# Transformer layer: recurrent, stick-breaking and memory branches, then a gated feed-forward

A Trainium2 kernel in Tile, and a series of changes to it. Each change is traced through the code, then its result is given.

The kernel runs one layer over 1024 tokens of width 1024, and most fp32 weights and activations are split into a high and a low part and multiplied in three passes, as in `mm3`. `stage2` walks sixteen chunks of 64 tokens for four head pairs, forming the products A, W, Y and S in PSUM, with Vector and Scalar copies between them and a state `U` carried from chunk to chunk. `out_proj` adds the residual, normalises and transposes into `raw0` and `raw1`, its `sums` combines those blocks, and `up_phase` runs seven products per weight block. Tiles come from pools in which each tag has a fixed number of slots, and the framework derives the waits from the tile accesses. `pinned` additionally holds an instruction in program order while `self.pin` is set.

## The inputs

The reference program's inputs, by name, type and shape:

~~~text
x: float32 [1, 1024, 1024]
mem: float32 [1, 256, 1024]
norm1_g: float32 [1, 1024]
w_in: float32 [1, 1024, 6912]
shift_mu: float32 [1, 1792]
decay_w0: float32 [1, 512]
decay_w2: float32 [1, 64, 512]
iclr_a0: float32 [1, 512]
iclr_a2: float32 [1, 64, 512]
gate_g2: float32 [1, 128, 512]
k_k: float32 [1, 512]
k_a: float32 [1, 512]
r_k: float32 [1, 8, 64]
lnx_g: float32 [1, 512]
lnx_b: float32 [1, 512]
vres_v0: float32 [0, 512]
vres_v1: float32 [0, 512, 32]
vres_v2: float32 [0, 32, 512]
sb_q_norm_g: float32 [1, 64]
sb_k_norm_g: float32 [1, 64]
mem_norm_g: float32 [1, 1024]
w_mem_kv: float32 [1, 1024, 1024]
mem_q_norm_g: float32 [1, 128]
mem_k_norm_g: float32 [1, 128]
w_branch: float32 [1, 3, 512, 1024]
w_out: float32 [1, 1024, 1024]
norm2_g: float32 [1, 1024]
w_up: float32 [1, 1024, 5632]
conv_w: float32 [1, 3, 5632]
conv_b: float32 [1, 5632]
w_down: float32 [1, 2816, 1024]
~~~

## The kernel

This version passes the check below. Parts that the changes do not touch are left out, as marked.

~~~python
import itertools
import math
from contextlib import ExitStack
import numpy as np
import concourse.bass as bass
import concourse.tile as tile
from concourse import mybir
from concourse._compat import with_exitstack
F32 = mybir.dt.float32
F32R = mybir.dt.float32r
BF16 = mybir.dt.bfloat16
AF = mybir.ActivationFunctionType
ALU = mybir.AluOpType
AX = mybir.AxisListType
T = 1024
D = 1024
C = 64
NC = T // C
NG = NC // 2
FF = 2816
NF = FF // 128
MEM = 256
SBD = 64
OFF = 19.4
EXPM = math.exp(-0.5)
PCOLS = {}
# ... lines 27 to 34 left out
NPAR = _n
KON = {}
# ... lines 37 to 40 left out
NKON = _n
class Trunk:
    def __init__(self, ctx, tc, I, out):
        self.ctx, self.tc, self.nc, self.I, self.out = ctx, tc, tc.nc, I, out
        self.uid = 0
        self.pin = False
    def nm(self, s):
        self.uid += 1
        return f"{s}_{self.uid}"
    def t4(self, tag="w4", dt=F32, n=1024):
        pool = self.pool_a if tag in ("A", "it") else self.pool_w
        return pool.tile([128, n], dt, name=self.nm(tag), tag=tag, bufs=self.bufs_w[tag])
    def ps(self, tag="g"):
        return self.pool_ps.tile([128, 512], F32, name=self.nm(tag), tag=tag, bufs=self.bufs_p[tag])
    def small(self, tag, shape, dt=F32, bufs=2):
        return self.pool_s.tile(shape, dt, name=self.nm(tag), tag=tag, bufs=bufs)
    def par(self, name, i=0, n=1):
        o, _ = PCOLS[name]
        return self.params[:, o + i : o + i + n]
    def load_w(self, src):
        raw = self.pool_wt.tile([128, 1024], F32, name=self.nm("wr"), tag="wr", bufs=2)
        self.nc.sync.dma_start(raw, src)
        return raw
    def split_raw(self, raw, hi, lo):
        self.nc.scalar.activation(hi, raw, AF.Copy)
        self.nc.gpsimd.tensor_tensor(lo, raw, hi.bitcast(F32), ALU.subtract)
        return hi, lo
    def split_w(self, src):
        raw = self.load_w(src)
        hi = self.pool_wt.tile([128, 1024], F32R, name=self.nm("wh"), tag="wh", bufs=2)
        lo = self.pool_wt.tile([128, 1024], F32R, name=self.nm("wl"), tag="wl", bufs=2)
        return self.split_raw(raw, hi, lo)
    def mm3(self, outs, w, x, first, last):
        for pi, (a, b) in enumerate(((0, 0), (0, 1), (1, 0))):
            for h, o in enumerate(outs):
                self.mmul(o, w[a], x[b][h], start=(first and pi == 0), stop=(last and pi == 2))
    def proj(self, src):
        w = self.split_w(src)
        out = [self.ps("mm"), self.ps("mm")]
        for k in range(8):
            ks = slice(k * 128, (k + 1) * 128)
            self.mm3(out, [a[:, ks] for a in w], self.xin(k), k == 0, k == 7)
        return out
    def transpose(self, out, in_):
        n = in_.shape[0]
        self.pinned(self.nc.tensor.transpose(out, in_, self.ident[:n, :n]))
    def pinned(self, ins):
        if self.pin:
            self.tc.keep_in_program_order(ins)
    def mmul(self, *a, **k):
        self.pinned(self.nc.tensor.matmul(*a, **k))
    def colsum(self, out, sq, ones, start=True, stop=True):
        for q in (0, 64):
            self.mmul(out[q : q + 64], sq[:, q : q + 64], ones, start=start, stop=stop)
    def setup(self):
        nc, tc = self.nc, self.tc
        E = self.ctx.enter_context
        self.pool_c = E(tc.tile_pool(name="const", bufs=1))
        self.bufs_p = {"mm": 4, "g": 4}
        self.pool_ps = E(tc.tile_pool(name="psum", bufs=4, space=bass.MemoryType.PSUM))
        self.pool_d = E(tc.tile_pool(name="dram", bufs=1, space=bass.MemoryType.DRAM))
        self.pool_wt = E(tc.tile_pool(name="weights", bufs=2))
        self.pool_s = E(tc.tile_pool(name="small", bufs=2))
        self.kon = self.pool_c.tile([128, NKON], F32, name="kon")
        self.params = self.pool_c.tile([128, NPAR], F32, name="params")
        nc.sync.dma_start(self.params, self.I["params"])
        def kon(n):
            o, w = KON[n]
            return self.kon[:, o : o + w]
        self.ident, self.blk, self.ones = kon("ident"), kon("blk"), kon("ones")
        self.mm_mask, self.ind = kon("mm"), kon("ind")
        self.scr = self.pool_d.tile([4, NG, 128, 1024], F32, name="scr")
        self.mad = self.pool_d.tile([128, 64, 64], F32, name="mad")
        self.vd = self.pool_d.tile([2, 2, NG, 64, 4, 64], F32, name="vd")
        self.td = self.pool_d.tile([2, NG, 2, 64, 2, 128], F32, name="td")
        self.yd = self.pool_d.tile([3, 4, 128, 1024], F32, name="yd")
        self.mrd = self.pool_d.tile([8, 128, 1024], F32, name="mrd")
        self.gsd = self.pool_d.tile([3, 8, 128, 1024], F32, name="gsd")
        self.x2d = self.pool_d.tile([8, 128, 1024], F32, name="x2d")
        self.vmd = self.pool_d.tile([128, 1024], F32, name="vmd")
        self.vsd = self.pool_d.tile([T + 1, 512], F32, name="vsd")
        self.actd = self.pool_d.tile([NF // 2, 7, 128, 512], F32, name="actd")
        self.ggd = self.pool_d.tile([4, 2, 128, 1024], F32, name="ggd")
    def consts(self):
        nc = self.nc
        self.half = self.pool_c.tile([128, 16], F32, name="half")
        nc.vector.memset(self.half, -0.5)
        self.offs = self.pool_c.tile([128, 2], F32, name="offs")
        nc.vector.memset(self.offs[:, 0:1], OFF)
        nc.vector.memset(self.offs[:, 1:2], -OFF)
        self.omm = self.pool_c.tile([128, 14], F32, name="omm")
        nc.vector.tensor_scalar(self.omm, self.par("mu", 0, 14), -1.0, 1.0, ALU.mult, ALU.add)
        self.omka = self.pool_c.tile([128, 4], F32, name="omka")
        nc.vector.tensor_scalar(self.omka, self.par("k_a", 0, 4), -1.0, 1.0, ALU.mult, ALU.add)
    def rsqrt(self, out, ss, n, scale, eps):
        nc = self.nc
        t = self.small("rs", [128, 16])
        nc.vector.tensor_scalar(t[:, :n], ss, scale, eps, ALU.mult, ALU.add)
        nc.gpsimd.tensor_tensor(out, t[:, :n], self.half[:, :n], ALU.pow)
    def startup(self):
# ... lines 141 to 143 left out
        for k in range(8):
# ... lines 145 to 148 left out
            hi = self.pool_x.tile([128, 1024], F32R, name=f"xhi{k}")
            lo = self.pool_x.tile([128, 1024], F32R, name=f"xlo{k}")
# ... lines 151 to 154 left out
            if k < 6 and k % 2 == 0:
                if k < 4:
                    hi = self.pool_wt.tile([128, 1024], F32R, name=self.nm("wh"), tag="wh", bufs=2)
                    lo = self.pool_wt.tile([128, 1024], F32R, name=self.nm("wl"), tag="wl", bufs=2)
# ... lines 159 to 186 left out
    def row_norm(self, sq):
# ... lines 188 to 192 left out
        self.rsc = self.pool_c.tile([128, 8], F32, name="rsc")
        self.rsqrt(self.rsc, pst[:, :8], 8, 1.0 / D, 1e-6)
        self.rscn = self.pool_c.tile([128, 8], F32, name="rscn")
        nc.vector.tensor_scalar(self.rscn, self.rsc, -1.0, None, ALU.mult)
        self.rsc2 = self.pool_c.tile([128, 32], F32, name="rsc2")[:, :8]
        nc.vector.tensor_tensor(self.rsc2, self.rsc, self.rsc, ALU.mult)
        self.rbc = self.pool_x.tile([128, 1024], F32, name="rbc")
# ... lines 200 to 202 left out
    def row_spread(self):
        for h, pt in enumerate(self.bcast_heads(self.rex)):
            self.nc.scalar.activation(self.rbc[:, h * 512 : (h + 1) * 512], pt, AF.Copy)
    def shifted(self, ti, tag, pp=None):
        nc = self.nc
        pp = pp or self.proj(self.I["w_in"][ti])
# ... lines 209 to 232 left out
    def head_ss(self, sq):
        nc = self.nc
        pst = self.ps("g")
        for j in range(8):
            self.colsum(pst[:, 2 * j : 2 * j + 2], sq[:, j * 128 : (j + 1) * 128], self.ind)
        return pst[:, :16]
    def c8(self, x):
        return x.rearrange("p (c s) -> p c s", c=8)
    def spill(self, p, h, o, src, eng):
        eng.dma_start(
            self.scr[p, h * 4 : h * 4 + 4, :, o : o + 256].rearrange("g q c -> q g c"),
            src[:, :1024].rearrange("q (g c) -> q g c", g=4),
        )
# ... lines 246 to 259 left out
    def settle(self):
        self.marks.update(self.fresh)
        self.fresh.clear()
    def rwkv_prep(self, p, krv, need):
# ... lines 264 to 279 left out
        P = self.t4("qk")
# ... lines 281 to 328 left out
        def chain(h):
# ... lines 330 to 340 left out
            return bk, ra
        def gram(h, f, bk, ra):
            mt = self.t4("at")
            mt4 = mt.rearrange("p (c h t) -> p c h t", c=4, h=2)
# ... lines 345 to 360 left out
        def decayed(h, bk):
            bp = self.t4("it")
            nc.gpsimd.tensor_tensor(
                self.c8(bp), self.c8(bk), pc[:, h * 8 : h * 8 + 8].unsqueeze(2).to_broadcast([128, 8, 128]), ALU.mult)
            return bp
# ... lines 366 to 406 left out
    def inverse(self):
        nc = self.nc
        X = self.inst
        for s in range(1, 63):
            n = 63 - s
            tmp = self.t4("it")
            tv = tmp[:, : s * n].rearrange("p (j t) -> p j t", j=s)
            self.pinned(nc.vector.tensor_tensor(tv, X[:, 0:s, s : s + 1].to_broadcast([128, s, n]), X[:, s : s + 1, s + 1 : 64].to_broadcast([128, s, n]), ALU.mult))
            yield
            self.pinned(nc.vector.tensor_tensor(X[:, 0:s, s + 1 : 64], X[:, 0:s, s + 1 : 64], tv, ALU.add))
            yield
        nc.vector.memset(X.rearrange("p s t -> p (s t)")[:, 0 : 64 * 64 : 65], 1.0)
        for p in range(4):
            for h2 in range(2):
                for cc in range(2):
                    i0 = p * 32 + h2 * 16 + cc
                    nc.gpsimd.dma_start(self.td[p // 2, :, h2, :, p % 2, cc * 64 : cc * 64 + 64], X[i0 : i0 + 15 : 2])
                    for _ in range(3):
                        yield
    def stage2(self):
        nc = self.nc
        self.y = [self.t4("qk") for _ in range(4)]
        uv = self.t4("ys", n=512).rearrange("p (u c) -> p u c", u=8)
        U, v1s = [uv[:, p] for p in range(4)], [uv[:, 4 + p] for p in range(4)]
        nc.gpsimd.memset(uv[:, 0:4], 0.0)
        hq = [slice(0, 64), slice(64, 128)]
        heads = [(p, h2) for p in range(4) for h2 in range(2)]
        A, Y, W, S = (slice(o, o + 64) for o in range(0, 256, 64))
        Ls, VTs = {}, {}
        norm = iter(())
        def load(g, p, what="LV"):
            if "L" in what:
                last = (g * 4 + p) % 8 == 7
                Ls[g, p] = self.t4("it", n=1080)[:, :1024] if last else self.t4("at")
                nc.sync.dma_start(Ls[g, p], self.scr[p, g])
            if "V" in what and p % 2 == 0:
                V2 = self.t4("qk")
                for h2 in range(2):
                    nc.sync.dma_start(V2[hq[h2], h2 * 256 : h2 * 256 + 256], self.vd[p // 2, h2, g].rearrange("s c i -> s (c i)"))
                nc.sync.dma_start(V2[:, 512:768], self.td[p // 2, g].rearrange("h s p i -> (h s) (p i)"))
                for i in range(2):
                    VTs[g, p + i] = [V2[:, h2 * 256 + i * 128 : h2 * 256 + i * 128 + 128] for h2 in range(2)], V2[:, 512 + i * 128 : 640 + i * 128]
        for p in range(4):
            load(0, p, "L")
        yield
        for p in range(0, 4, 2):
            load(0, p, "V")
        yield
        for p in range(4):
            load(1, p)
        yield
        for c in range(NC):
            g, cc = c // 2, c % 2
            us = []
            for p in range(4):
                L, (V, TT) = Ls[g, p], VTs[g, p]
                us.append((
                    U[p], L[:, cc * 128 : (cc + 1) * 128], L[:, 256 + cc * 128 : 256 + (cc + 1) * 128],
                    L[:, 512 + cc * 256 : 512 + (cc + 1) * 256], [v[:, cc * 64 : (cc + 1) * 64] for v in V],
                    TT[:, cc * 64 : (cc + 1) * 64], v1s[p], self.ps("g")))
            def state(o, rs):
                for p, h2 in heads if c else ():
                    Up, ra, _, _, _, _, _, pb = us[p]
                    q = hq[h2]
                    self.mmul(pb[q, o], ra[q, rs], Up[q], start=True, stop=False)
            state(A, Y)
            for p, h2 in heads:
                _, _, _, M, wv, _, v1, pb = us[p]
                self.mmul(pb[hq[h2], A], M[hq[h2], h2 * 128 + 64 : h2 * 128 + 128], wv[h2][hq[h2]], start=(c == 0), stop=True)
                if h2 == 1:
                    nc.vector.tensor_copy(v1, pb[:, A])
            yield
            next(norm, None)
            for p, h2 in heads:
                _, _, _, _, wv, tt, v1, pb = us[p]
                self.mmul(pb[hq[1 - h2], W], tt[hq[h2]], v1[hq[h2]], start=True, stop=True)
                if h2 == 1:
                    for q, w in zip(hq, wv[::-1]):
                        nc.scalar.activation(w[q], pb[q, W], AF.Copy)
            yield
            next(norm, None)
            state(Y, A)
            for p, (Up, ra, bt, M, wv, tt, v1, pb) in enumerate(us):
                for h2, q in enumerate(hq):
                    self.mmul(pb[q, Y], M[:, h2 * 128 : h2 * 128 + 64], wv[h2], start=(c == 0), stop=True)
                if c < NC - 1:
                    for h2, q in enumerate(hq):
                        self.mmul(pb[q, S], bt[:, q], wv[h2], start=True, stop=True)
                    nc.vector.scalar_tensor_tensor(Up, Up, self.pc[p][:, c : c + 1], pb[:, S], ALU.mult, ALU.add)
                for h2, q in enumerate(hq):
                    nc.scalar.activation(self.y[p][cc * 64 : cc * 64 + 64, g * 128 + h2 * 64 : g * 128 + h2 * 64 + 64], pb[q, Y], AF.Copy)
            if cc and g + 2 < NG:
                for p in range(4):
                    load(g + 2, p)
            yield
            next(norm, None)
            if c % 4 == 3:
                for _ in norm:
                    pass
                norm = self.norm_quarter(c // 4)
        for _ in norm:
            next(norm, None)
            yield
    def norm_quarter(self, i):
        nc = self.nc
        nm, vs = self.small("hn", [128, 16]), self.small("hn", [128, 16])
        ys = [y[:, i * 256 : (i + 1) * 256] for y in self.y]
        for p, y in enumerate(ys):
            nc.vector.tensor_reduce(nm[:, p * 4 : p * 4 + 4], y.rearrange("p (g i) -> p g i", i=64), AX.X, ALU.add)
        nc.vector.tensor_scalar(nm, nm, -1.0 / 64, None, ALU.mult)
        yield
        groups = [[(y[:, j * 64 : (j + 1) * 64], p * 4 + j) for j in range(4)] for p, y in enumerate(ys)]
        for gs in groups:
            for y, j in gs:
                junk = self.small("jk", [128, 64], bufs=1)
                nc.scalar.activation(junk, y, AF.Square, bias=nm[:, j : j + 1], accum_out=vs[:, j : j + 1])
            yield
        rs = self.small("hf", [128, 16], bufs=4)
        self.rsqrt(rs, vs, 16, 1.0 / 64, 64e-5)
        yield
        for gs in groups:
            for y, j in gs:
                nc.vector.tensor_scalar(y, y, nm[:, j : j + 1], rs[:, j : j + 1], ALU.add, ALU.mult)
            yield
# ... lines 531 to 550 left out
    def load_gg(self, p):
        gg, bg = self.t4("at"), self.t4("at")
        self.nc.sync.dma_start(gg, self.ggd[p, 0])
        self.nc.sync.dma_start(bg, self.ggd[p, 1])
        return gg, bg
# ... lines 556 to 564 left out
            def mm(kk, j):
                k = kt * 2 + kk
                w = slice(kk * 512, (kk + 1) * 512)
                js = slice((jg * 4 + j) * 128, (jg * 4 + j + 1) * 128)
                for pi, (a, b) in enumerate(((self.xhi, hi), (self.xlo, hi), (self.xhi, lo))):
                    self.mmul(out[jg][j], a[k][:, js], b[:, w], start=(k == 0 and pi == 0), stop=(k == 7 and pi == 2))
# ... lines 571 to 602 left out
    def spread_last(self):
# ... lines 604 to 609 left out
        nc.vector.tensor_copy(self.vlast, pt[:, :32])
    def head_norm(self, pst, nh, width, fold, neg=None):
        nc = self.nc
        n = 8 * nh
# ... lines 614 to 623 left out
        return f
    def proj_item(self, src, fin, hook={}):
        w = self.split_w(src)
        yield
# ... lines 628 to 639 left out
    def close_gates(self):
        while self.open_gates:
            self.open_gates.pop(0)()
    def stream(self, items):
        gens = [i for i in items if not callable(i)]
        started = [0]
        def start(n):
            while started[0] <= min(n, len(gens) - 1):
                next(gens[started[0]])
                started[0] += 1
        n = 0
        for it in items:
# ... lines 652 to 654 left out
            else:
                start(n + 1)
                n += 1
                yield from it
    def gate_item(self, b, d, hook={}, keep=None):
        nc = self.nc
        def fin(pp):
# ... lines 662 to 665 left out
            def close():
                nc.scalar.activation(g, g, AF.Sigmoid)
                if keep is None:
                    nc.scalar.dma_start(self.gsd[b, d], g)
                else:
                    keep["g", d] = g
            self.open_gates.append(close)
        return self.proj_item(self.I["w_in"][30 + b * 8 + d], fin, hook)
    def sb_qk(self, p, out):
# ... lines 675 to 677 left out
        def k_fin(pp):
            kr, sq = self.t4(), self.t4()
            for h in range(2):
                nc.scalar.activation(kr[:, h * 512 : (h + 1) * 512], pp[h], AF.Copy)
            nc.scalar.activation(sq, kr, AF.Square)
            st["k"] = sq, kr
        def k_ss():
            st["ex"] = self.expand_heads(self.head_norm(self.head_ss(st["k"][0]), 2, SBD, 1.0))
        def k_bc():
            kr = st["k"][1]
            bc = self.bcast_heads(st["ex"])
            for h in range(2):
                hs = slice(h * 512, (h + 1) * 512)
                nc.vector.scalar_tensor_tensor(kr[:, hs], kr[:, hs], self.par("sbk"), bc[h], ALU.mult, ALU.mult)
            st["K"] = [], []
        def k_split(i):
            kr = st["k"][1]
            K, KL = st["K"]
# ... lines 696 to 702 left out
        def q_fin(pp):
            qr, sq = self.t4(), self.t4()
            for h in range(2):
                nc.scalar.activation(qr[:, h * 512 : (h + 1) * 512], pp[h], AF.Copy)
            nc.scalar.activation(sq, qr, AF.Square)
            st["q"] = sq, qr
        def q_split(i):
            qr = st["q"][1]
            st.setdefault("S", []).append(self.t4("qk", F32R))
            S = st["S"][i]
# ... lines 713 to 718 left out
        def q_ss():
            nf = self.small("nf", [128, 16])
            st["f"] = self.head_norm(self.head_ss(st["q"][0]), 2, SBD, SBD ** -0.5, nf)
# ... lines 722 to 725 left out
    def sb_attn(self, qk, need):
# ... lines 727 to 729 left out
        def front(u):
# ... lines 731 to 733 left out
            W = (b + 1) * 128
# ... lines 735 to 744 left out
        def weigh(u):
            W = (units[u][3] + 1) * 128
            sn = st[u]
            self.pinned(nc.vector.tensor_tensor_scan(sn[:, :W][:, ::-1], sn[:, :W][:, ::-1], self.smask[:, 1024 - W :][:, ::-1], 1.0, ALU.mult, ALU.max))
        def mid(u):
            b = units[u][3]
            W = (b + 1) * 128
# ... lines 752 to 800 left out
    def mem_kv(self):
        nc = self.nc
        mhi, mlo, sqs, st = [], [], [], {}
        def prep():
# ... lines 805 to 816 left out
            sqs.append(sq)
        def ss():
            pst = self.ps("g")
            for j in range(2):
# ... lines 821 to 828 left out
        def mx(t, k, cs):
            o = (k % 4) * 256
            return t[k // 4][:, o + cs.start : o + cs.stop]
# ... lines 832 to 902 left out
    def mem_q(self, h, out, hook):
        nc = self.nc
        st = []
        def fin(pp):
# ... lines 907 to 913 left out
            st.extend((sq, qhi, qlo))
        def ss():
            sq, qhi, qlo = st
            pst = self.ps("g")
            for j in range(8):
                self.colsum(pst[:, j : j + 1], sq[:, j * 128 : (j + 1) * 128], self.ones[:, 0:1])
            out.extend((qhi, qlo, self.head_norm(pst, 1, 128, 128 ** -0.5)))
# ... lines 921 to 978 left out
    def split_y(self, ys, last=False):
# ... lines 980 to 982 left out
        else:
            hi = self.pool_a.tile([128, 4, 1024], F32R, name=self.nm("yhi"), tag="inst")
# ... lines 985 to 992 left out
    def load_y(self, b):
        ys = []
        for k in range(4):
            y = self.t4("w4")
            self.nc.sync.dma_start(y, self.yd[b, k])
            ys.append(y)
        return self.split_y(ys)
    def branch_mm(self, d, w, y, out, k):
        ks = slice(k * 256 + (d % 2) * 128, k * 256 + (d % 2) * 128 + 128)
        self.mm3(out, [a[:, ks] for a in w], [[y[k][i][:, h * 512 : (h + 1) * 512] for h in range(2)] for i in range(2)], k == 0, k == 3)
    def branch_item(self, b, d, st, first):
        nc = self.nc
        if d % 2 == 0:
# ... lines 1006 to 1027 left out
        yield
    def branch(self, b, first):
        st = {}
        def load():
            st["y"] = self.load_y(b)
        items = []
# ... lines 1034 to 1038 left out
    def load_wo(self, k):
        slots = ["qk"] * 8 + ["at"] * 6 + ["it", "sp"]
        hl = [self.pool_l.tile([128, 1024], F32R, name="wo_sp", tag="sp", bufs=1) if s == "sp" else self.t4(s, F32R) for s in slots[2 * k : 2 * k + 2]]
        self.wo.append(self.split_raw(self.load_w(self.I["w_out"][k]), *hl))
    def branch_last(self):
# ... lines 1044 to 1046 left out
        mg = lambda name, shape: self.pool_l.tile(shape, F32R, name=name, tag="l4")
# ... lines 1048 to 1078 left out
    def out_proj(self):
# ... lines 1080 to 1083 left out
        raw0 = self.pool_a.tile([128, 8, 512], F32, name="raw0", tag="inst")
        raw1 = [self.t4("A").rearrange("p (k t) -> p k t", k=2) for _ in range(4)]
        def mm(tts, hooks={}):
            pp = [[self.ps("mm"), self.ps("mm")] for _ in tts]
            for k in range(8):
                for tt, o in zip(tts, pp):
                    if tt < 4:
                        w = [self.mg0[i][k // 2][:, k % 2, tt * 128 : (tt + 1) * 128] for i in range(2)]
                    else:
                        w = [self.mg1[i][tt // 2 - 2][k // 4][:, k % 4, (tt % 2) * 128 : (tt % 2 + 1) * 128] for i in range(2)]
                    self.mm3(o, w,
                             [[wo[k][i][:, n * 512 : (n + 1) * 512] for n in range(2)] for i in range(2)], k == 0, k == 7)
                for tt in hooks.get(k, ()):
                    late(tt)
            return pp
        def norm(tt, pp):
            x = self.t4()
            sq = self.t4() if tt < 7 else self.pool_l.tile([128, 1024], F32, name="sq7", tag="sp", bufs=1)
            nc.sync.dma_start(x, self.I["x"][tt * 128 : (tt + 1) * 128, :])
            ss = self.small("ss2", [128, 2])
            for n in range(2):
                ns = slice(n * 512, (n + 1) * 512)
                nc.vector.tensor_tensor(x[:, ns], pp[n], x[:, ns], ALU.add)
                nc.scalar.activation(sq[:, ns], x[:, ns], AF.Square, accum_out=ss[:, n : n + 1])
            nc.scalar.dma_start(self.x2d[tt], x)
            rs = self.small("rs2", [128, 1])
            nc.vector.tensor_tensor(rs, ss[:, 0:1], ss[:, 1:2], ALU.add)
            self.rsqrt(rs, rs, 1, 1.0 / D, 1e-6)
            nc.scalar.activation(sq, x, AF.Copy, scale=rs)
            return sq
        def spread(tt, sq):
            tl = slice((tt % 4) * 128, (tt % 4 + 1) * 128)
            for kb in range(2):
                pt = self.ps("g")
                for kk in range(4):
                    k = kb * 4 + kk
                    self.transpose(pt[:, kk * 128 : (kk + 1) * 128], sq[:, k * 128 : (k + 1) * 128])
                for kk in range(4):
                    k = kb * 4 + kk
                    dst = raw0[:, k, tl] if tt < 4 else raw1[k // 2][:, k % 2, tl]
                    src = pt[:, kk * 128 : (kk + 1) * 128]
                    if kk < 2:
                        nc.scalar.activation(dst, src, AF.Copy, scale=self.par("g2", k))
                    else:
                        nc.vector.tensor_scalar(dst, src, self.par("g2", k), None, ALU.mult)
        def halves(j):
            return [raw0[:, 2 * j : 2 * j + 2], raw0[:, 4 + 2 * j : 6 + 2 * j], raw1[j], raw1[2 + j]]
        def sums(t0, t1):
            ts = slice(t0, t1)
            for j in range(2):
                b11, b21, b12, b22 = (x[:, :, ts] for x in halves(j))
                nc.vector.tensor_tensor(b11, b12, b11, ALU.subtract)
                nc.vector.tensor_tensor(t2[j][:, :, ts], b22, b11, ALU.subtract)
            for j in range(2):
                b11, b21, b12, b22 = (x[:, :, ts] for x in halves(j))
                nc.vector.tensor_tensor(b12, b22, b12, ALU.subtract)
                nc.vector.tensor_tensor(b21, t2[j][:, :, ts], b21, ALU.subtract)
        def split(name, src, eng, ts=slice(0, 512)):
            for j in range(2):
                hi, lo = self.B[name][0][j][:, :, ts], self.B[name][1][j][:, :, ts]
                nc.scalar.activation(hi, src[j][:, :, ts], AF.Copy)
                self.pinned(eng.tensor_tensor(lo, src[j][:, :, ts], hi.bitcast(F32), ALU.subtract))
        def operand(name, pool, tag, **kw):
            self.B[name] = [[pool.tile([128, 2, 512], F32R, name=f"B{name}_{i}_{j}", tag=tag, **kw) for j in range(2)] for i in range(2)]
        def late(tt):
            spread(tt, sqs.pop(tt))
            if tt == 3:
                for i in (0, 1):
                    operand(("11", "21")[i], self.pool_l, "l4")
                    split(("11", "21")[i], [halves(j)[i] for j in range(2)], nc.gpsimd)
            elif tt == 5:
                sums(0, 256)
            elif tt > 5:
                sums(128 * tt - 512, 128 * tt - 384)
        self.B, sqs = {}, {}
        t2 = [self.pool_wt.tile([128, 2, 512], F32, name=self.nm("t2"), tag="wr", bufs=2) for _ in range(2)]
        self.early = []
        l4 = lambda name, dt: self.pool_l.tile([128, 1024], dt, name=self.nm(name), tag="l4")
        def weights(m, tag):
            w = self.t4(tag)
            nc.sync.dma_start(w, self.I["w_up"][m])
            hi, lo = (self.pool_wt.tile([128, 1024], F32R, name=self.nm(t), tag=t, bufs=2) for t in ("wh", "wl"))
            self.early.append(self.split_raw(w, hi, lo))
            return w
        def weight_sums(w1):
            w2, s = l4("wsec", F32), l4("wsum", F32)
            nc.sync.dma_start(w2, self.I["w_up"][1])
            nc.gpsimd.tensor_tensor(s[:, :512], w2[:, :512], w2[:, 512:], ALU.add)
            nc.gpsimd.tensor_tensor(s[:, 512:], s[:, :512], w1[:, :512], ALU.subtract)
            self.early.append(self.split_raw(s, l4("wsh", F32R), l4("wsl", F32R)))
            nc.gpsimd.tensor_tensor(w2[:, :512], w1[:, :512], w2[:, :512], ALU.subtract)
            nc.gpsimd.tensor_tensor(s[:, 512:], w1[:, 512:], s[:, 512:], ALU.subtract)
            self.early += [w2, s]
        first = mm((0, 1))
        w1 = weights(0, "at")
        for tt in range(2):
            sqs[tt] = norm(tt, first[tt])
        for tt in range(2, 8):
            pp = mm((tt,), {3: (0,), 6: (1,)} if tt == 2 else {4: (tt - 1,)})[0]
            if tt == 5:
                weight_sums(w1)
            if tt == 7:
                weights(NF, "qk")
            sqs[tt] = norm(tt, pp)
        return [halves(j) for j in range(2)], t2, operand, split, late
    def r4(self, tag="r4", dt=F32, n=1024):
        return self.pool_r.tile([128, n], dt, name=self.nm(tag), tag=tag, bufs=self.bufs_r[tag])
    def up_phase(self, raws, t2, operand, split, late):
        nc = self.nc
        old, new = slice(0, 384), slice(384, 512)
        operand("T2", self.pool_r, "T2", bufs=4)
        operand("T1", self.pool_l, "l4")
        operand("T3", self.pool_r, "T3", bufs=4)
        operand("22", self.pool_r, "T22", bufs=4)
        src = {"T2": t2, "T1": [h[0] for h in raws], "T3": [h[2] for h in raws], "22": [h[3] for h in raws], "T4": [h[1] for h in raws]}
        inst = self.pool_a.tile([128, 8, 512], F32, name="gall", tag="inst")
        g_all, sa = inst[:, 0:4], inst[:, 4:8]
        side = {1: "11", 2: "21", 3: "22", 4: "T4", 5: "T1", 6: "T2", 7: "T3"}
        pairs = [(o + 2 * f, f, o > 0) for f in range(NF // 2) for o in (0, NF)]
        W, st = {}, {}
        def load(n):
            if n < len(pairs):
                tag, m = ("rw", pairs[n][0]) if n % 2 == 0 else ("wr", pairs[n][0])
                pool = self.pool_r if n % 2 == 0 else self.pool_wt
                W[n] = [pool.tile([128, 1024], F32, name=self.nm(tag), tag=tag, bufs=2) for _ in range(2)]
                for i in range(2):
                    nc.sync.dma_start(W[n][i], self.I["w_up"][m + i])
        def hl(src, pool, tags, n=1024):
            hi, lo = (pool.tile([128, n], F32R, name=self.nm(t), tag=t, bufs=16 if t == "l4" else 2) for t in tags)
            nc.scalar.activation(hi, src, AF.Copy)
            nc.gpsimd.tensor_tensor(lo, src, hi.bitcast(F32), ALU.subtract)
            return hi, lo
        L, R = slice(0, 512), slice(512, 1024)
        def prep1(n):
            w = self.early[4 * n] if n < 2 else hl(W[n][0], self.pool_wt, ("wh", "wl"))
            st[n, 1], st[n, 2] = [[x[:, c] for x in w] for c in (L, R)]
        def prep2(n):
            if n == 0:
                w = self.early[1]
            else:
                w1, w2 = W[n]
                s = self.t4("it")
                st[n, "s"] = s
                nc.gpsimd.tensor_tensor(s[:, L], w2[:, L], w2[:, R], ALU.add)
                nc.gpsimd.tensor_tensor(s[:, R], s[:, L], w1[:, L], ALU.subtract)
                w = hl(s, self.pool_l, ("l4", "l4"))
            st[n, 5], st[n, 6] = [[x[:, c] for x in w] for c in (L, R)]
        def prep3(n):
            if n == 0:
                w2, s4 = self.early[2], self.early[3][:, R]
            else:
                w1, w2 = W.pop(n)
                s = st.pop((n, "s"))
                s4 = self.pool_r.tile([128, 552], F32, name=self.nm("s4"), tag="s4", bufs=1)[:, :512]
                nc.gpsimd.tensor_tensor(w2[:, L], w1[:, L], w2[:, L], ALU.subtract)
                nc.gpsimd.tensor_tensor(s4, w1[:, R], s[:, R], ALU.subtract)
            w = hl(w2, self.pool_wt, ("wh", "wl"))
            st[n, 7], st[n, 4] = [[x[:, c] for x in w] for c in (L, R)]
            if n:
                st[n, 3] = hl(s4, self.pool_l, ("l4", "l4"), 512)
        def product(n, i, bank, first, last):
            w, b = st.pop((n, i)), self.B[side[i]]
            for k in range(4):
                ks = slice(k * 128, (k + 1) * 128)
                for pi, (u, v) in enumerate(((0, 0), (0, 1), (1, 0))):
                    self.mmul(
                        bank, w[u][:, ks], b[v][k // 2][:, k % 2], start=(first and k == 0 and pi == 0),
                        stop=(k == 3 and pi == 2), skip_group_check=not first)
        def bank():
            return self.ps("mm")
        def u_tile(scalar=False):
            u = self.r4("u", n=1026)
            if scalar:
                nc.scalar.activation(u[:, 0:2], self.ones[:, 0:2], AF.Copy, scale=0.0)
            else:
                self.pinned(nc.vector.memset(u[:, 0:2], 0.0))
            return u
# ... lines 1261 to 1273 left out
        def conv(n, i, u):
            sg = None if pairs[n][2] else self.pool_l.tile([128, 2, 512], F32, name=self.nm("sg"), tag="sp", bufs=1)
            for h in range(2):
                conv_half(n, i, u, sg, h)
        def act_sums(f, late):
            a11, a21, a12, a22 = (g_all[:, j] for j in range(4))
            tt = lambda o, x, y, op: self.pinned(nc.vector.tensor_tensor(o, x, y, op))
            if not late:
                tt(sa[:, 0], a21, a22, ALU.add)
                tt(sa[:, 1], sa[:, 0], a11, ALU.subtract)
                for j, src in ((0, a11), (1, a12), (3, a22)):
                    nc.scalar.dma_start(self.actd[f, j], src)
            else:
                tt(sa[:, 2], a11, a21, ALU.subtract)
# ... lines 1288 to 1290 left out
        def step(n, i):
            if i == 1:
                A = st[n, "A"] = bank()
                product(n, 1, A, True, True)
                p1 = st[n, "p1"] = self.r4("p1", n=512)
                nc.scalar.activation(p1, A, AF.Copy)
            elif i == 2:
                A = st.pop((n, "A"))
                product(n, 2, A, False, True)
                u = st[n, "u1"] = u_tile(n < 2)
                nc.scalar.activation(u[:, L2], A, AF.Copy)
            elif i == 5:
                C = st[n, "C"] = bank()
                product(n, 5, C, True, True)
            elif i == 6:
                Bk = st[n, "B"] = bank()
                product(n, 6, Bk, True, True)
                if (n, "u1") not in st:
                    st[n, "u1"] = u_tile()
                self.pinned(nc.vector.tensor_tensor(st[n, "u1"][:, R2], Bk, st[n, "p1"], ALU.add))
                if n and pairs[n - 1][2]:
                    act_sums(pairs[n - 1][1], True)
            elif i == 7:
                Bk = st.pop((n, "B"))
                product(n, 7, Bk, False, True)
                v = st[n, "u2"] = u_tile()
                nc.vector.tensor_tensor(v[:, L2], Bk, st.pop((n, "p1")), ALU.add)
                nc.vector.tensor_tensor(v[:, R2], st[n, "C"], v[:, L2], ALU.add)
            elif i == 40:
                Dk = st[n, "D"] = bank()
                product(n, 4, Dk, True, True)
            elif i in (4, 41):
                if i == 4:
                    step(n, 40)
                Dk = st.pop((n, "D"))
                v = st[n, "u2"]
                nc.vector.tensor_tensor(v[:, L2], v[:, L2], Dk, ALU.subtract)
                if n + 1 < len(pairs):
                    conv(n, 1, st.pop((n, "u2")))
            elif i == 3:
                C = st.pop((n, "C"))
                product(n, 3, C, False, True)
                u = st.pop((n, "u1"))
                nc.vector.tensor_tensor(u[:, R2], C, u[:, R2], ALU.add)
                if n + 1 == len(pairs):
                    conv(n, 1, st.pop((n, "u2")))
                conv(n, 0, u)
                if pairs[n][2]:
                    act_sums(pairs[n][1], False)
                    if n + 1 == len(pairs):
                        act_sums(pairs[n][1], True)
        def u1_first(n):
            A = st.pop((n, "A"))
            product(n, 2, A, False, True)
            u = st[n, "u1"]
            nc.scalar.activation(u[:, L2], A, AF.Copy)
        def parts(name, eng):
            for ts in (old, new):
                split(name, src[name], eng, ts)
        self.pin = True
        prep1(0)
        prep1(1)
        split("T2", src["T2"], nc.vector, old)
        split("22", src["22"], nc.gpsimd, old)
        step(0, 1)
        step(1, 1)
        late(7)
        split("T2", src["T2"], nc.vector, new)
        split("22", src["22"], nc.gpsimd, new)
        load(1)
        prep2(0)
        parts("T1", nc.vector)
        step(0, 2)
        step(1, 2)
        prep3(0)
        parts("T3", nc.vector)
        operand("T4", self.pool_a, "A", bufs=4)
        split("T4", src["T4"], nc.vector)
        st[0, 3] = hl(self.early[3][:, R], self.pool_l, ("l4", "l4"), 512)
        for i in (6, 5, 7, 4, 3):
            step(0, i)
            if i == 5:
                prep2(1)
            if i == 4:
                load(2)
        prep3(1)
        for n in range(1, len(pairs)):
            order = (6, 5, 40, 7, 41, 3) if n == 1 else (1, 5, 6, 2, 7, 4, 3)
            nxt = n + 1
            more = nxt < len(pairs)
            for i in order:
                if i == 2:
                    u1_first(n)
                else:
                    step(n, i)
                if not more:
                    continue
                if i == 5:
                    load(nxt + 1)
                if i == (6 if n > 1 else 5):
                    prep2(nxt)
                if i == (2 if n > 1 else 7):
                    prep1(nxt)
                if i == 3:
                    prep3(nxt)
    def down_phase(self):
        nc = self.nc
        NP = NF // 2
# ... lines 1399 to 1401 left out
        keep = self.pool_a.tile([128, 8, 512], F32, name="keep", tag="inst")
        p1, q = keep[:, 0:4], keep[:, 4:8]
        us = [self.pool_wt.tile([128, 2, 512], F32, name=self.nm("u23"), tag="wl", bufs=2) for _ in range(2)]
        U = [us[tt // 2][:, tt % 2] for tt in range(4)]
        T, ready = {}, {}
        def t_sums(f):
            w1 = self.r4("u", n=1026)
            w2 = self.pool_wt.tile([128, 1024], F32, name=self.nm("wr"), tag="wr", bufs=2)
            nc.sync.dma_start(w1[:, :1024], self.I["w_down"][2 * f])
            nc.sync.dma_start(w2[:, :512], self.I["w_down"][2 * f + 1, :, 512:1024])
            T[f] = self.pool_l.tile([128, 2, 512], F32, name=self.nm("dT"), tag="l4")
            self.pinned(nc.vector.tensor_tensor(T[f][:, 0], w1[:, 512:1024], w1[:, 0:512], ALU.subtract))
            self.pinned(nc.vector.tensor_tensor(T[f][:, 1], w2[:, :512], T[f][:, 0], ALU.subtract))
        def prep(s):
            i, f = steps[s]
            if s in (2, 3):
                raw = self.pool_l.tile([128, 1024], F32, name=self.nm("draw"), tag="l4")
            else:
                tag = "rw" if s < 2 or s % 3 == 1 else "T22"
                raw = self.pool_r.tile([128, 1024], F32, name=self.nm("draw"), tag=tag, bufs={"rw": 2, "T22": 4}[tag])
# ... lines 1422 to 1430 left out
            A = self.pool_r.tile([128, 2, 512], F32R, name=self.nm("da"), tag="T3", bufs=4)
            Wt = self.pool_r.tile([128, 2, 512], F32R, name=self.nm("dw"), tag="T2", bufs=4)
# ... lines 1433 to 1437 left out
        def residual(half, n, tt):
            return self.x2d[half * 4 + tt, :, n * 512 : (n + 1) * 512]
        def xtiles(half, n):
            t = [self.t4("it").rearrange("p (k t) -> p k t", k=2),
                 self.pool_l.tile([128, 2, 512], F32, name=self.nm("dx"), tag="sp", bufs=1)]
            x = [t[tt // 2][:, tt % 2] for tt in range(4)]
            for tt in range(4):
                nc.sync.dma_start(x[tt], residual(half, n, tt))
            return x
        def put(half, n, tt, src):
            row = half * 4 + tt
            self.pinned(nc.scalar.dma_start(self.out[0, row * 128 : (row + 1) * 128, n * 512 : (n + 1) * 512], src))
# ... lines 1450 to 1458 left out
        def release():
            for args in puts:
                put(*args)
            puts.clear()
# ... lines 1463 to 1484 left out
        def last_residual():
            for tt in range(4):
                nc.sync.dma_start(q[:, tt], residual(0, 0, tt))
                self.pinned(nc.vector.tensor_tensor(p1[:, tt], p1[:, tt], q[:, tt], ALU.add))
# ... lines 1489 to 1528 left out
    def run(self):
# ... lines 1530 to 1532 left out
        self.pool_x = sx.enter_context(tc.tile_pool(name="xp", bufs=1))
        self.pool_a = sr.enter_context(tc.tile_pool(name="ap", bufs=1, side="right"))
        self.bufs_w = {"w4": 3, "A": 4, "qk": 8, "at": 7, "ys": 1, "it": 1}
        self.pc = [self.pool_a.tile([128, NC], F32, name=f"pc{p}") for p in range(4)]
        self.inst = self.pool_a.tile([128, 64, 64], F32, name="inst", tag="inst")
# ... lines 1538 to 1540 left out
        self.pool_w = sw.enter_context(tc.tile_pool(name="w1", bufs=1, side="right"))
# ... lines 1542 to 1582 left out
        def need(name):
            while name not in marks:
                next(pump)
# ... lines 1586 to 1602 left out
        self.pool_l = sl.enter_context(tc.tile_pool(name="l4", bufs=16))
# ... lines 1604 to 1607 left out
        self.pool_r = sr.enter_context(tc.tile_pool(name="ff", bufs=2, side="right", reuse_waits="tile"))
# ... lines 1609 to 1612 left out
def layout(inputs):
# ... lines 1614 to 1618 left out
    par = np.concatenate([
        col(g["norm1_g"][0], 8), col(g["shift_mu"][0], 14), col(g["decay_w0"][0], 4), col(g["iclr_a0"][0], 4),
        col(g["k_k"][0], 4), col(g["k_a"][0], 4), col(g["r_k"][0].reshape(-1), 4), col(g["lnx_g"][0], 4), col(g["lnx_b"][0], 4),
        np.tile(g["sb_q_norm_g"][0], 2)[:, None], np.tile(g["sb_k_norm_g"][0], 2)[:, None], col(g["mem_norm_g"][0], 8),
# ... lines 1623 to 1626 left out
    def put(n, a):
        o, w = KON[n]
        kon[:, o : o + w] = a
# ... lines 1630 to 1657 left out
def build(nc, arrays):
    I = {k: nc.dram_tensor(f"in_{k}_dram", a.shape, mybir.dt.from_np(a.dtype), kind="ExternalInput").ap() for k, a in arrays.items()}
    out = nc.dram_tensor("out_0_dram", (1, T, D), F32, kind="ExternalOutput").ap()
    with tile.TileContext(nc) as tc, ExitStack() as ctx:
        Trunk(ctx, tc, I, out).run()
# ... lines 1663 to 1671 left out
~~~

## The check

Each version is built for the chip and then run in the instruction-level simulator with its race detector on. The run must end, and the outputs must be finite and agree with the reference within bounds. A version can fail by a data race (a PSUM bank conflict among them), a semaphore race, a deadlock, NaN or inf, wrong values, a read of memory that it has not written, or a refusal by the build. The simulator fills memory that was never written with NaN and refuses most reads of bytes that still belong to an earlier tile. Tile gives a tile its slot at its first write; tiles of one tag take their slots in the order in which the code first writes them, while other ready work may be reordered; a deadlock over slots is found when the kernel is built.

## Change 1, to the kernel above

~~~diff
--- before.py
+++ after.py
@@ -427,11 +427,9 @@
         nc = self.nc
         self.y = [self.t4("qk") for _ in range(4)]
         uv = self.t4("ys", n=512).rearrange("p (u c) -> p u c", u=8)
-        U, v1s = [uv[:, p] for p in range(4)], [uv[:, 4 + p] for p in range(4)]
+        U, v1 = [uv[:, p] for p in range(4)], [uv[:, 4 + p] for p in range(4)]
         nc.gpsimd.memset(uv[:, 0:4], 0.0)
         hq = [slice(0, 64), slice(64, 128)]
-        heads = [(p, h2) for p in range(4) for h2 in range(2)]
-        A, Y, W, S = (slice(o, o + 64) for o in range(0, 256, 64))
         Ls, VTs = {}, {}
         norm = iter(())
         def load(g, p, what="LV"):
@@ -451,59 +449,62 @@
         yield
         for p in range(0, 4, 2):
             load(0, p, "V")
-        yield
-        for p in range(4):
-            load(1, p)
-        yield
-        for c in range(NC):
+        for _ in range(2):
+            yield
+        pb = [self.ps("g") for _ in range(4)]
+        def bank(c, j):
+            o = c % 2 * 256 + j * 64
+            return [b[:, o : o + 64] for b in pb]
+        def operands(c, p):
             g, cc = c // 2, c % 2
-            us = []
-            for p in range(4):
-                L, (V, TT) = Ls[g, p], VTs[g, p]
-                us.append((
-                    U[p], L[:, cc * 128 : (cc + 1) * 128], L[:, 256 + cc * 128 : 256 + (cc + 1) * 128],
-                    L[:, 512 + cc * 256 : 512 + (cc + 1) * 256], [v[:, cc * 64 : (cc + 1) * 64] for v in V],
-                    TT[:, cc * 64 : (cc + 1) * 64], v1s[p], self.ps("g")))
-            def state(o, rs):
-                for p, h2 in heads if c else ():
-                    Up, ra, _, _, _, _, _, pb = us[p]
-                    q = hq[h2]
-                    self.mmul(pb[q, o], ra[q, rs], Up[q], start=True, stop=False)
-            state(A, Y)
-            for p, h2 in heads:
-                _, _, _, M, wv, _, v1, pb = us[p]
-                self.mmul(pb[hq[h2], A], M[hq[h2], h2 * 128 + 64 : h2 * 128 + 128], wv[h2][hq[h2]], start=(c == 0), stop=True)
-                if h2 == 1:
-                    nc.vector.tensor_copy(v1, pb[:, A])
-            yield
-            next(norm, None)
-            for p, h2 in heads:
-                _, _, _, _, wv, tt, v1, pb = us[p]
-                self.mmul(pb[hq[1 - h2], W], tt[hq[h2]], v1[hq[h2]], start=True, stop=True)
-                if h2 == 1:
-                    for q, w in zip(hq, wv[::-1]):
-                        nc.scalar.activation(w[q], pb[q, W], AF.Copy)
-            yield
-            next(norm, None)
-            state(Y, A)
-            for p, (Up, ra, bt, M, wv, tt, v1, pb) in enumerate(us):
+            L, (V, TT) = Ls[g, p], VTs[g, p]
+            return (L[:, cc * 128 : (cc + 1) * 128], L[:, 256 + cc * 128 : 256 + (cc + 1) * 128], L[:, 512 + cc * 256 : 512 + (cc + 1) * 256],
+                    [v[:, cc * 64 : (cc + 1) * 64] for v in V], TT[:, cc * 64 : (cc + 1) * 64])
+        def finish(c):
+            us = [operands(c, p) for p in range(4)]
+            Y, S = bank(c, 1), bank(c, 3)
+            for p, (ra, _, _, _, _) in enumerate(us) if c else ():
+                for q in hq:
+                    self.mmul(Y[p][q], ra[q, 0:64], U[p][q], start=True, stop=False)
+            g, r = c // 2, slice(c % 2 * 64, c % 2 * 64 + 64)
+            for p, (_, bt, M, wv, _) in enumerate(us):
                 for h2, q in enumerate(hq):
-                    self.mmul(pb[q, Y], M[:, h2 * 128 : h2 * 128 + 64], wv[h2], start=(c == 0), stop=True)
+                    self.mmul(Y[p][q], M[:, h2 * 128 : h2 * 128 + 64], wv[h2], start=(c == 0), stop=True)
                 if c < NC - 1:
                     for h2, q in enumerate(hq):
-                        self.mmul(pb[q, S], bt[:, q], wv[h2], start=True, stop=True)
-                    nc.vector.scalar_tensor_tensor(Up, Up, self.pc[p][:, c : c + 1], pb[:, S], ALU.mult, ALU.add)
+                        self.mmul(S[p][q], bt[:, q], wv[h2], start=True, stop=True)
+                    nc.vector.scalar_tensor_tensor(U[p], U[p], self.pc[p][:, c : c + 1], S[p], ALU.mult, ALU.add)
                 for h2, q in enumerate(hq):
-                    nc.scalar.activation(self.y[p][cc * 64 : cc * 64 + 64, g * 128 + h2 * 64 : g * 128 + h2 * 64 + 64], pb[q, Y], AF.Copy)
-            if cc and g + 2 < NG:
-                for p in range(4):
-                    load(g + 2, p)
-            yield
-            next(norm, None)
-            if c % 4 == 3:
+                    nc.scalar.activation(self.y[p][r, g * 128 + h2 * 64 : g * 128 + h2 * 64 + 64], Y[p][q], AF.Copy)
+        def begin(c):
+            us = [operands(c, p) for p in range(4)]
+            A, W = bank(c, 0), bank(c, 2)
+            for p, (ra, _, M, wv, _) in enumerate(us):
+                for q in hq if c else ():
+                    self.mmul(A[p][q], ra[q, 64:128], U[p][q], start=True, stop=False)
+                for h2, q in enumerate(hq):
+                    self.mmul(A[p][q], M[q, h2 * 128 + 64 : h2 * 128 + 128], wv[h2][q], start=(c == 0), stop=True)
+                nc.vector.tensor_copy(v1[p], A[p])
+            for p, (_, _, _, wv, tt) in enumerate(us):
+                for h2 in range(2):
+                    self.mmul(W[p][hq[1 - h2]], tt[hq[h2]], v1[p][hq[h2]], start=True, stop=True)
+                for q, w in zip(hq, wv[::-1]):
+                    nc.scalar.activation(w[q], W[p][q], AF.Copy)
+        for c in range(NC + 1):
+            if c:
+                finish(c - 1)
+            if c < NC:
+                begin(c)
+            if c % 4 == 0 and c:
                 for _ in norm:
                     pass
-                norm = self.norm_quarter(c // 4)
+                norm = self.norm_quarter(c // 4 - 1)
+            if c % 2 == 0 and c // 2 + 1 < NG:
+                for p in range(4):
+                    load(c // 2 + 1, p)
+            for _ in range(3 if c < NC else 1):
+                yield
+                next(norm, None)
         for _ in norm:
             next(norm, None)
             yield
~~~

The change allocates four `pb` banks once for all of `stage2`, splits each chunk into `finish` and `begin` alternating between bank halves, and moves loads and norms accordingly. Two things are to be checked: whether other users of "g" can still make progress while `pb` is held, and whether every `start=True` in a bank leaves the sums still open there intact.

`pb = [self.ps("g") for _ in range(4)]` holds all four "g" slots from the matmuls of `begin(0)` to the copies in `finish(15)`. In that span `finish`, `begin` and `load` take no other PSUM tile, they read `self.scr`, `self.vd`, `self.td`, `self.pc` and their own tiles, and they read nothing that `norm_quarter` writes. A later "g" tile waits for `finish(15)`, which waits for nothing from it. `proj` uses "mm".

Each pair has its own bank. The Trainium skill's PSUM page says that a start clears the written-bits of the bank in the quadrants written, and leaves the data. In `begin`, `A` is opened, completed by `M` and copied to `v1` before `W` starts. In `finish`, `Y` is completed before `S` starts, so the later copy still reads its data. The two `q` halves are different quadrants. `W` waits for `v1`, and same-bank ordering puts `Y` after the copies of `W`.

At even c from 2 on, `load` follows `finish(c - 1)`: two groups are eight tiles, one in "it" and seven in "at".

Verdict: it passes the check.

Result: the version passed the check.

## Change 2, on top of change 1

~~~diff
--- before.py
+++ after.py
@@ -430,12 +430,12 @@
         U, v1 = [uv[:, p] for p in range(4)], [uv[:, 4 + p] for p in range(4)]
         nc.gpsimd.memset(uv[:, 0:4], 0.0)
         hq = [slice(0, 64), slice(64, 128)]
+        heads = [(p, h2) for p in range(4) for h2 in range(2)]
         Ls, VTs = {}, {}
         norm = iter(())
         def load(g, p, what="LV"):
             if "L" in what:
-                last = (g * 4 + p) % 8 == 7
-                Ls[g, p] = self.t4("it", n=1080)[:, :1024] if last else self.t4("at")
+                Ls[g, p] = self.t4("it" if (g * 4 + p) % 8 == 7 else "at")
                 nc.sync.dma_start(Ls[g, p], self.scr[p, g])
             if "V" in what and p % 2 == 0:
                 V2 = self.t4("qk")
@@ -478,13 +478,16 @@
                     nc.scalar.activation(self.y[p][r, g * 128 + h2 * 64 : g * 128 + h2 * 64 + 64], Y[p][q], AF.Copy)
         def begin(c):
             us = [operands(c, p) for p in range(4)]
-            A, W = bank(c, 0), bank(c, 2)
+            A, Y, W = (bank(c, j) for j in range(3))
             for p, (ra, _, M, wv, _) in enumerate(us):
                 for q in hq if c else ():
                     self.mmul(A[p][q], ra[q, 64:128], U[p][q], start=True, stop=False)
                 for h2, q in enumerate(hq):
                     self.mmul(A[p][q], M[q, h2 * 128 + 64 : h2 * 128 + 128], wv[h2][q], start=(c == 0), stop=True)
                 nc.vector.tensor_copy(v1[p], A[p])
+            for p, h2 in heads if c else ():
+                q = hq[h2]
+                self.mmul(Y[p][q], us[p][0][q, 0:64], U[p][q], start=True, stop=False)
             for p, (_, _, _, wv, tt) in enumerate(us):
                 for h2 in range(2):
                     self.mmul(W[p][hq[1 - h2]], tt[hq[h2]], v1[p][hq[h2]], start=True, stop=True)
~~~

The change adds matmuls of the state into `Y` to `begin`, ahead of the `W` matmuls, leaves `finish` as it was, and gives "it" loads the default width. Two things are to be checked: whether each `Y[p]` holds the state term exactly once when it is copied out, despite the `W` starts in its bank, and whether every "it" user fits the slot.

`finish(c)` opens `Y[p][q]` again with `start=True`, which overwrites what `begin(c)` put there, and `M` then accumulates. `U` is unchanged between the two, so the state term is counted once, whatever bits the `W` starts cleared. An "it" tile of 1024 columns covers the slices of `L`, which end at 512 + 2 * 256 = 1024, and the slot is as large as the tag's largest tile.

What decides is the order inside a bank. At c = 1, p = 0, h2 = 1, the new matmul reads stationary partitions 64 to 127 and writes `Y[0]` on partitions 64 to 127. The first `W` matmul has h2 = 0: `tt[hq[0]]` lies on partitions 0 to 63, and its output `W[0][hq[1]]` is partitions 64 to 127 of the same bank.

The wait of that `W` on the `tensor_copy` into `v1[0]`, which precedes the `Y` matmuls, covers `A` sums alone. Nothing that `W` reads comes from `Y`, Tile gives two TensorE instructions on one bank queue order only, and no other engine touches that bank between them, so no wait orders the two. The Trainium skill's PSUM page states that two row tiles of one tiling mode writing one bank and quadrant collide, with an error from four fp32 columns up; here there are 64.

Verdict: it fails with a data race.

Result: the version failed with a data race.

~~~text
PsumBankConflict: PSUM bank conflict (core 0): PE WRITE(g_1247_6981) and the earlier PE WRITE(g_1247_6981) both use PSUM bank 6, partitions 64-95, and nothing orders them: the earlier instruction is PE instruction #4126 and engine PE is only synchronized with PE instructions through #4124. PSUM collision: two Tensor Engine matmuls from different row tiles (stationary operands at SBUF partitions 64 and 0, tiling mode 64x64) write the same PSUM bank quadrant (partitions 64-127 and 64-127) without ordering. The PE array runs different row tiles of one tiling mode concurrently; on trn2 this is NRT error 1004 (PSUM_COLLISION) at 4 or more fp32 columns per matmul and silently wrong sums at 1-2 columns. Order the two with a semaphore wait, or put them on different banks. (neuron-cc's scheduler fences such pairs, in a pass concourse does not run; Tile serializes the accesses to each PSUM bank.)
[cut]
~~~

## Change 3, to the kernel above

This one passes the check and is taken as given; later changes start from it.

~~~diff
--- before.py
+++ after.py
@@ -1103,13 +1103,13 @@
             ss = self.small("ss2", [128, 2])
             for n in range(2):
                 ns = slice(n * 512, (n + 1) * 512)
-                nc.vector.tensor_tensor(x[:, ns], pp[n], x[:, ns], ALU.add)
-                nc.scalar.activation(sq[:, ns], x[:, ns], AF.Square, accum_out=ss[:, n : n + 1])
+                self.pinned(nc.vector.tensor_tensor(x[:, ns], pp[n], x[:, ns], ALU.add))
+                self.pinned(nc.scalar.activation(sq[:, ns], x[:, ns], AF.Square, accum_out=ss[:, n : n + 1]))
             nc.scalar.dma_start(self.x2d[tt], x)
             rs = self.small("rs2", [128, 1])
-            nc.vector.tensor_tensor(rs, ss[:, 0:1], ss[:, 1:2], ALU.add)
+            self.pinned(nc.vector.tensor_tensor(rs, ss[:, 0:1], ss[:, 1:2], ALU.add))
             self.rsqrt(rs, rs, 1, 1.0 / D, 1e-6)
-            nc.scalar.activation(sq, x, AF.Copy, scale=rs)
+            self.pinned(nc.scalar.activation(sq, x, AF.Copy, scale=rs))
             return sq
         def spread(tt, sq):
             tl = slice((tt % 4) * 128, (tt % 4 + 1) * 128)
~~~

## Change 4, on top of change 3

~~~diff
--- before.py
+++ after.py
@@ -1109,8 +1109,7 @@
             rs = self.small("rs2", [128, 1])
             self.pinned(nc.vector.tensor_tensor(rs, ss[:, 0:1], ss[:, 1:2], ALU.add))
             self.rsqrt(rs, rs, 1, 1.0 / D, 1e-6)
-            self.pinned(nc.scalar.activation(sq, x, AF.Copy, scale=rs))
-            return sq
+            return sq, lambda: self.pinned(nc.scalar.activation(sq, x, AF.Copy, scale=rs))
         def spread(tt, sq):
             tl = slice((tt % 4) * 128, (tt % 4 + 1) * 128)
             for kb in range(2):
@@ -1123,26 +1122,33 @@
                     dst = raw0[:, k, tl] if tt < 4 else raw1[k // 2][:, k % 2, tl]
                     src = pt[:, kk * 128 : (kk + 1) * 128]
                     if kk < 2:
-                        nc.scalar.activation(dst, src, AF.Copy, scale=self.par("g2", k))
+                        self.pinned(nc.scalar.activation(dst, src, AF.Copy, scale=self.par("g2", k)))
                     else:
-                        nc.vector.tensor_scalar(dst, src, self.par("g2", k), None, ALU.mult)
+                        self.pinned(nc.vector.tensor_scalar(dst, src, self.par("g2", k), None, ALU.mult))
         def halves(j):
             return [raw0[:, 2 * j : 2 * j + 2], raw0[:, 4 + 2 * j : 6 + 2 * j], raw1[j], raw1[2 + j]]
-        def sums(t0, t1):
+        def sums(t0, t1, parts=(0, 1)):
             ts = slice(t0, t1)
+            tt = lambda *a: self.pinned(nc.vector.tensor_tensor(*a, ALU.subtract))
+            for part in parts:
+                for j in range(2):
+                    b11, b21, b12, b22 = (x[:, :, ts] for x in halves(j))
+                    if part == 0:
+                        tt(b11, b12, b11)
+                        tt(t2[j][:, :, ts], b22, b11)
+                    else:
+                        tt(b12, b22, b12)
+                        tt(b21, t2[j][:, :, ts], b21)
+        def high(name, src, ts=slice(0, 512)):
             for j in range(2):
-                b11, b21, b12, b22 = (x[:, :, ts] for x in halves(j))
-                nc.vector.tensor_tensor(b11, b12, b11, ALU.subtract)
-                nc.vector.tensor_tensor(t2[j][:, :, ts], b22, b11, ALU.subtract)
-            for j in range(2):
-                b11, b21, b12, b22 = (x[:, :, ts] for x in halves(j))
-                nc.vector.tensor_tensor(b12, b22, b12, ALU.subtract)
-                nc.vector.tensor_tensor(b21, t2[j][:, :, ts], b21, ALU.subtract)
-        def split(name, src, eng, ts=slice(0, 512)):
+                self.pinned(nc.scalar.activation(self.B[name][0][j][:, :, ts], src[j][:, :, ts], AF.Copy))
+        def low(name, src, eng, ts=slice(0, 512)):
             for j in range(2):
                 hi, lo = self.B[name][0][j][:, :, ts], self.B[name][1][j][:, :, ts]
-                nc.scalar.activation(hi, src[j][:, :, ts], AF.Copy)
                 self.pinned(eng.tensor_tensor(lo, src[j][:, :, ts], hi.bitcast(F32), ALU.subtract))
+        def split(*a):
+            high(*a[:2], *a[3:])
+            low(*a)
         def operand(name, pool, tag, **kw):
             self.B[name] = [[pool.tile([128, 2, 512], F32R, name=f"B{name}_{i}_{j}", tag=tag, **kw) for j in range(2)] for i in range(2)]
         def late(tt):
@@ -1153,8 +1159,8 @@
                     split(("11", "21")[i], [halves(j)[i] for j in range(2)], nc.gpsimd)
             elif tt == 5:
                 sums(0, 256)
-            elif tt > 5:
-                sums(128 * tt - 512, 128 * tt - 384)
+            elif tt == 6:
+                sums(256, 384)
         self.B, sqs = {}, {}
         t2 = [self.pool_wt.tile([128, 2, 512], F32, name=self.nm("t2"), tag="wr", bufs=2) for _ in range(2)]
         self.early = []
@@ -1177,18 +1183,21 @@
         first = mm((0, 1))
         w1 = weights(0, "at")
         for tt in range(2):
-            sqs[tt] = norm(tt, first[tt])
+            sqs[tt], scale = norm(tt, first[tt])
+            scale()
         for tt in range(2, 8):
+            self.pin = tt == 7
             pp = mm((tt,), {3: (0,), 6: (1,)} if tt == 2 else {4: (tt - 1,)})[0]
             if tt == 5:
                 weight_sums(w1)
             if tt == 7:
                 weights(NF, "qk")
-            sqs[tt] = norm(tt, pp)
-        return [halves(j) for j in range(2)], t2, operand, split, late
+            sqs[tt], scale = norm(tt, pp)
+            scale()
+        return [halves(j) for j in range(2)], t2, operand, high, low, late, sums
     def r4(self, tag="r4", dt=F32, n=1024):
         return self.pool_r.tile([128, n], dt, name=self.nm(tag), tag=tag, bufs=self.bufs_r[tag])
-    def up_phase(self, raws, t2, operand, split, late):
+    def up_phase(self, raws, t2, operand, high, low, late, sums):
         nc = self.nc
         old, new = slice(0, 384), slice(384, 512)
         operand("T2", self.pool_r, "T2", bufs=4)
@@ -1344,35 +1353,47 @@
             product(n, 2, A, False, True)
             u = st[n, "u1"]
             nc.scalar.activation(u[:, L2], A, AF.Copy)
-        def parts(name, eng):
-            for ts in (old, new):
-                split(name, src[name], eng, ts)
+        hi = lambda name, ts: high(name, src[name], ts)
+        lo = lambda name, ts, eng=nc.vector: low(name, src[name], eng, ts)
         self.pin = True
         prep1(0)
         prep1(1)
-        split("T2", src["T2"], nc.vector, old)
-        split("22", src["22"], nc.gpsimd, old)
+        hi("T2", old)
         step(0, 1)
         step(1, 1)
         late(7)
-        split("T2", src["T2"], nc.vector, new)
-        split("22", src["22"], nc.gpsimd, new)
+        sums(384, 512, (0,))
+        hi("22", old)
+        lo("22", old, nc.gpsimd)
+        lo("T2", old)
+        hi("T2", new)
+        lo("T2", new)
+        sums(384, 512, (1,))
+        hi("T1", old)
+        hi("22", new)
+        lo("22", new, nc.gpsimd)
         load(1)
         prep2(0)
-        parts("T1", nc.vector)
+        hi("T1", new)
+        for ts in (old, new):
+            lo("T1", ts)
         step(0, 2)
         step(1, 2)
         prep3(0)
-        parts("T3", nc.vector)
+        step(0, 6)
+        for ts in (old, new):
+            hi("T3", ts)
+            lo("T3", ts)
+        st[0, 3] = hl(self.early[3][:, R], self.pool_l, ("l4", "l4"), 512)
         operand("T4", self.pool_a, "A", bufs=4)
-        split("T4", src["T4"], nc.vector)
-        st[0, 3] = hl(self.early[3][:, R], self.pool_l, ("l4", "l4"), 512)
-        for i in (6, 5, 7, 4, 3):
-            step(0, i)
-            if i == 5:
-                prep2(1)
-            if i == 4:
-                load(2)
+        step(0, 5)
+        hi("T4", slice(0, 512))
+        lo("T4", slice(0, 512))
+        prep2(1)
+        step(0, 7)
+        step(0, 4)
+        load(2)
+        step(0, 3)
         prep3(1)
         for n in range(1, len(pairs)):
             order = (6, 5, 40, 7, 41, 3) if n == 1 else (1, 5, 6, 2, 7, 4, 3)
~~~

The change divides `split` into `high` and `low` and `sums` into parts, pins more of `out_proj`, and reorders the opening of `up_phase`. Two things are to be checked: whether columns 384 to 512 of `t2` and the raw halves are final before `high` and `low` read them, and whether the pinned order lets tiles in "A", "wr" and "l4" obtain their slots.

`late(7)` writes columns 384 to 512 of `raw1`, and `sums(384, 512, (0,))` right after it sets `b11` and `t2` there. `hi("T2", new)`, `lo("T2", new)` and `hi("T1", new)` all come later. `sums(384, 512, (1,))` finishes `b12` and `b21` before any "T3" or "T4" read. `sums` never writes `b22`, so "22" needs only the spread. Reads of `old` rest on `sums(0, 256)` and `sums(256, 384)` in `late`.

The two `t2` tiles fill "wr"; their last readers, `lo("T2", new)` and `sums(384, 512, (1,))`, precede `load(1)`. The four `raw1` tiles fill "A"; the reads for "22" and "T3" precede the first write of "T4" in `hi("T4", slice(0, 512))`.

Of sixteen "l4" slots, "11", "21" and "T1" keep twelve and `weight_sums` has four. For `st[0, 3]`, the high part takes the slot of `early[2]`, last read in `prep3(0)`. The low part, an unpinned subtraction, takes one of `early[1]` after `step(0, 5)`. Its first reader is `step(0, 3)`, so no pinned instruction blocks that release.

Verdict: it passes the check.

Result: the version passed the check.
